# A change to a kernel

A Trainium2 kernel in Tile. Each change is traced through the code before it is run; then its result is given, and at the end why.

## The inputs

From the reference program:

~~~python
D_MODEL = 1024
BATCH = 1
SEQ = 512
DEPTH = 1
CTX_LEN = 256
GRID_W = 64
EPS = 1e-6
HG_HEADS = 4
HG_DK = 128
HG_DV = 128
HG_KDIM = HG_HEADS * HG_DK
HG_WIDTH = HG_HEADS * HG_DV
CHUNK = 32
HY_WIDTH = 512
HY_SHORT = 3
HY_EMB = 33
HY_FILTER_HIDDEN = 64
HY_FILTER_SCALE = 0.05
HY_DECAY_TARGET = 1e-2
HY_FAST_PCT = 0.3
HY_SLOW_PCT = 1.5
SPLIT_POINTS = (HG_KDIM, 2 * HG_KDIM, 3 * HG_KDIM, 3 * HG_KDIM + HG_WIDTH,
                3 * HG_KDIM + 2 * HG_WIDTH, 3 * HG_KDIM + 2 * HG_WIDTH + 3 * HY_WIDTH)
IN_WIDTH = 3 * HG_KDIM + 2 * HG_WIDTH + 3 * HY_WIDTH + 2 * D_MODEL
N_GROUPS = 4
EXPERTS_PER_GROUP = 8
TOP_K = 2
D_EXPERT = 512
kernel_name = "hybrid_hgrn2_hyena_hmoe_dit_block"
F32 = jnp.float32
~~~

## The kernel

This version passes the check below.

~~~python
import math
from contextlib import ExitStack
import concourse.bass as bass
import concourse.tile as tile
from concourse import mybir
from concourse.bass import ds
from concourse._compat import with_exitstack
F32 = mybir.dt.float32
F32R = mybir.dt.float32r
BF = mybir.dt.bfloat16
I32 = mybir.dt.int32
AF = mybir.ActivationFunctionType
OP = mybir.AluOpType
AX = mybir.AxisListType
P = 128
T = 512
NT = 4
TC = 256
D = 1024
KD = 8
H = 4
EPS = 1e-6
NE = 32
CAP = 64
NEXTRA = 15
NA = 19
NB = 23
NJ = 14
NU = 3
N8 = 9
TWO_PI_HI = 6.28125
TWO_PI_LO = 2.0 * math.pi - 6.28125
MAGIC = 12582912.0
C_ID, C_MF, C_MB, C_ONE, C_TRI, C_TOK, C_I8, C_I32, C_HALF, C_N = 0, 128, 256, 384, 512, 640, 644, 652, 684, 686
@with_exitstack
def kernel_body(ctx: ExitStack, tc: tile.TileContext, a, out, dbg=None):
    nc = tc.nc
    V, G = nc.vector, nc.gpsimd
    dbg = dbg or {}
    PSUM = bass.MemoryType.PSUM
    NOSYNC = mybir.DependencyInfo(mybir.DependencyClass.NoSync, mybir.DependencyReason.DATA)
    def dump(name, tile_ap, idx=None):
        if name in dbg:
            dst = dbg[name] if idx is None else dbg[name][idx]
            nc.sync.dma_start(dst, tile_ap)
    const = ctx.enter_context(tc.tile_pool(name="const", bufs=1))
    dram = ctx.enter_context(tc.tile_pool(name="dram", bufs=1, space=bass.MemoryType.DRAM))
    pp = ctx.enter_context(tc.tile_pool(name="pp", bufs=1, space=PSUM))
    base = ctx.enter_context(tc.tile_pool(name="base", bufs=1))
    mid = ctx.enter_context(tc.tile_pool(name="mid", bufs=1))
    front = ExitStack()
    fp = front.enter_context(tc.tile_pool(name="front", bufs=1))
    def ps_mm(shape=(P, 512)):
        return pp.tile(list(shape), F32, name="ps_mm", tag="mm", bufs=4)
    def ps_t(shape=(P, 512)):
        return pp.tile(list(shape), F32, name="ps_t", tag="t", bufs=4)
    def th(name, shape=(P, 512), dt=F32):
        return fp.tile(list(shape), dt, name=name, tag="h", bufs=NB)
    def tj(name, shape=(P, 512), dt=F32):
        return fp.tile(list(shape), dt, name=name, tag="j", bufs=NJ)
    def ta(name, shape=(P, 2, 512), dt=F32):
        return mid.tile(list(shape), dt, name=name, tag="a", bufs=NA)
    def unit(name, shape, dt=F32):
        return base.tile(list(shape), dt, name=name, tag="w8", bufs=NU)
    gate, users = [None], []
    def act(o, i, f, **kw):
        r = nc.scalar.activation(o, i, f, **kw)
        if f not in (AF.Copy, AF.Identity, AF.Square):
            users.append(r)
            if gate[0] is not None:
                tc.add_manual_dep(r.ins, gate[0].ins.name, NOSYNC, reason="activation table")
        return r
    def act_set(name):
        p = nc.scalar.preload_act_table_set(name)
        for r in users:
            tc.add_manual_dep(p.ins, r.ins.name, NOSYNC, reason="activation table")
        users.clear()
        gate[0] = p
    EXPLN, SIGM, SILU = "natural_log_exp_and_others", "sigmoid_and_others", "silu_and_others"
    def mm(o, l, r, start=True, stop=True):
        nc.tensor.matmul(o, l, r, start=start, stop=stop)
    def mm3(o, l, r, start, stop):
        mm(o, l[1], r[0], start, False)
        mm(o, l[0], r[1], False, False)
        mm(o, l[0], r[0], False, stop)
    def split(view, shape):
        hi = fp.tile(list(shape), F32R, name="wh", tag="wh", bufs=2)
        lo = fp.tile(list(shape), F32R, name="wl", tag="wl", bufs=2)
        act(hi, view, AF.Copy)
        V.tensor_sub(lo, view, hi)
        return hi, lo
    cst = const.tile([P, C_N], F32, name="cst")
    nc.sync.dma_start(cst, a["k_cst"])
    ident = cst[:, C_ID:C_ID + P]
    maskf = cst[:, C_MF:C_MF + P]
    maskb = cst[:, C_MB:C_MB + P]
    ones_m = cst[:, C_ONE:C_ONE + P]
    cT = const.tile([P, 2, KD], F32, name="cT")
    nc.scalar.dma_start(cT[:, 0, :], a["c"][0].rearrange("(p k) -> p k", k=KD))
    nc.scalar.dma_start(cT[:, 1, :], a["c_ctx"].rearrange("(p k) -> p k", k=KD))
    eps_t = const.tile([P, 1], F32, name="eps_t")
    V.memset(eps_t, EPS)
    zT = th("zT")
    nc.sync.dma_start(zT[0:33], a["k_z"])
    fw = const.tile([P, 2, 64], F32, name="fw")
    nc.scalar.dma_start(fw[0:33, 0], a["hy_filt_w1"][0])
    nc.scalar.dma_start(fw[0:64, 1], a["hy_filt_w2"][0])
    fcol = const.tile([P, 4], F32, name="fcol")
    for j, n in enumerate(("hy_filt_b1", "hy_filt_freq1", "hy_filt_b2", "hy_filt_freq2")):
        nc.scalar.dma_start(fcol[0:64, j:j + 1], a[n].rearrange("o h -> h o"))
    w3 = [th(f"w3{j}") for j in range(2)]
    for j in range(2):
        nc.scalar.dma_start(w3[j][0:64], a["hy_filt_w3"][0, :, j * 512:(j + 1) * 512])
    prow = th("prow", (P, P))
    V.memset(prow, 0.0)
    nc.scalar.dma_start(prow[0:36], a["hy_conv_w"][0].rearrange("w (n p) -> (w n) p", p=P))
    nc.scalar.dma_start(prow[36:48], a["hy_conv_b"][0].rearrange("(n p) -> n p", p=P))
    nc.scalar.dma_start(prow[48:52], a["hy_d"][0].rearrange("(n p) -> n p", p=P))
    nc.scalar.dma_start(prow[52:68], a["hgrn_lb"].rearrange("l d (h p) -> (l d h) p", p=P))
    nc.scalar.dma_start(prow[68:69], a["hgrn_norm_g"])
    n1c = const.tile([P, KD], F32, name="n1c")
    nc.scalar.dma_start(n1c, a["norm1_g"][0].rearrange("(p k) -> p k", k=KD))
    bcol = const.tile([P, 2, KD], F32, name="bcol")
    nc.scalar.dma_start(bcol, a["ada_b"][0, 0:2 * D].rearrange("(m p k) -> p m k", m=2, k=KD))
    prm = const.tile([P, P], F32, name="prm")
    pt = ps_t((P, P))
    nc.tensor.transpose(pt, prow, ident)
    V.tensor_copy(prm, pt)
    def cw(w, n):
        return prm[:, w * 12 + n:w * 12 + n + 1]
    def cb(n):
        return prm[:, 36 + n:37 + n]
    def hyd(n):
        return prm[:, 48 + n:49 + n]
    ng = prm[:, 68:69]
    xs_d = dram.tile([T, D], F32, name="xs_d")
    mrow_d = dram.tile([4, D], F32, name="mrow_d")
    tabf = [th(f"tabf{m}", (P, 2, 256)) for m in range(4)]
    for m in range(4):
        nc.sync.dma_start(tabf[m], a["k_tabf"][:, m])
    dec = [th(f"dec{m}") for m in range(4)]
    for m in range(4):
        nc.sync.dma_start(dec[m], a["k_dec"][m])
    xts = []
    for i in range(NT):
        x = ta("x", (P, D))
        nc.sync.dma_start(x, a["x"][0, i * P:(i + 1) * P, :])
        xts.append(x)
    cpos = th("cpos")
    nc.sync.dma_start(cpos, a["k_cpos"])
    rpos = [th("rpos") for i in range(NT)]
    for i in range(NT):
        nc.sync.dma_start(rpos[i], a["k_rpos"][i])
    ada_v = a["ada_w"][0].rearrange("(p k) n -> p k n", k=KD)
    w_in_v = a["w_in"][0].rearrange("(p k) n -> p k n", k=KD)
    def ada_rows(c0, ks, p):
        for k in ks:
            aw = unit("aw", (P, 2048))
            nc.sync.dma_start(aw, ada_v[:, k, c0:c0 + 2048])
            for j in range(4):
                mm(p[32 * j:32 * j + 32], ccs[:, k, :], aw[:, j * 512:(j + 1) * 512], k == 0, k == KD - 1)
    def columns2(c0, c1):
        w = unit("wi", (P, 2, KD, P))
        nc.sync.dma_start(w[:, 0], w_in_v[:, :, c0:c0 + P])
        nc.sync.dma_start(w[:, 1], w_in_v[:, :, c1:c1 + P])
        return w[:, 0], w[:, 1]
    def columns(c0):
        w = unit("wi", (P, KD, 256))
        nc.sync.dma_start(w, w_in_v[:, :, c0:c0 + 256])
        return w[:, :, 0:P], w[:, :, P:2 * P]
    ccs = const.tile([P, KD, 32], F32, name="ccs")
    V.memset(ccs, 0.0)
    act_set(SILU)
    for j in range(2):
        act(ccs[:, :, j], cT[:, j, :], AF.Silu)
    def sin_layer(ps, b, f, nm):
        x = th(nm + "a")[0:64]
        V.tensor_scalar(x, ps, fcol[0:64, b:b + 1], fcol[0:64, f:f + 1], op0=OP.add, op1=OP.mult)
        n = th(nm + "n")[0:64]
        V.tensor_scalar(n, x, 1.0 / (2.0 * math.pi), MAGIC, op0=OP.mult, op1=OP.add)
        V.tensor_scalar(n, n, MAGIC, None, op0=OP.subtract)
        V.scalar_tensor_tensor(x, n, -TWO_PI_HI, x, op0=OP.mult, op1=OP.add)
        V.scalar_tensor_tensor(x, n, -TWO_PI_LO, x, op0=OP.mult, op1=OP.add)
        V.tensor_scalar(x, x, 3.1415925, -3.1415925, op0=OP.min, op1=OP.max)
        s = th(nm + "s")[0:64]
        act(s, x, AF.Sin)
        return s
    pz = ps_t()
    mm(pz[0:64], fw[0:33, 0], zT[0:33])
    h1 = sin_layer(pz[0:64], 0, 1, "f1")
    pz = ps_t()
    mm(pz[0:64], fw[0:64, 1], h1)
    h2f = sin_layer(pz[0:64], 2, 3, "f2")
    act_set(EXPLN)
    def rstd_of(x, nm, junk, n=D):
        ss = const.tile([P, 1], F32, name=nm + "s", tag="st", bufs=8)
        act(junk, x, AF.Square, accum_out=ss)
        act(ss, ss, AF.Ln, scale=1.0 / n, bias=eps_t)
        r = const.tile([P, 1], F32, name=nm + "r", tag="st", bufs=8)
        act(r, ss, AF.Exp, scale=-0.5)
        return r
    for i, x in enumerate(xts):
        V.tensor_add(x[:, 0:512], x[:, 0:512], rpos[i])
        G.tensor_add(x[:, 512:1024], x[:, 512:1024], cpos)
        nc.scalar.dma_start(xs_d[i * P:(i + 1) * P, :], x)
        r = rstd_of(x, "x", th("junk", (P, D), BF))
        act(x, x, AF.Copy, scale=r)
    pada = ps_t()
    ada_rows(0, range(KD), pada)
    mr = th("mr")
    V.tensor_copy(mr, pada)
    pc = ps_t((P, KD, 2, 2))
    idv = ident.rearrange("p (x b) -> p x b", b=64)
    for k in range(KD):
        for hh in range(2):
            mm(pc[64 * hh:64 * hh + 64, k], mr[:, k::8], idv[:, :, 32 * hh:32 * hh + 2])
    mc = const.tile([P, KD, 2, 2], F32, name="mc")
    V.tensor_copy(mc, pc)
    gc = const.tile([P, 2, KD], F32, name="gc")
    sc = const.tile([P, 2, KD], F32, name="sc")
    for j in range(2):
        V.tensor_add(sc[:, j, :], mc[:, :, 0, j], bcol[:, 0, :])
        V.tensor_add(gc[:, j, :], mc[:, :, 1, j], bcol[:, 1, :])
        V.scalar_tensor_tensor(gc[:, j, :], gc[:, j, :], 1.0, n1c, op0=OP.add, op1=OP.mult)
    def norm_T(tiles, j, dst):
        n = len(tiles)
        for k in range(KD):
            p = (ps_mm if k % 2 and n == NT else ps_t)((P, n * P))
            for i, x in enumerate(tiles):
                nc.tensor.transpose(p[:, i * P:(i + 1) * P], x[:, k::8], ident)
            h = th("hraw", (P, n * P))
            V.tensor_scalar(h, p, gc[:, j, k:k + 1], sc[:, j, k:k + 1], op0=OP.mult, op1=OP.add)
            hi, lo = dst(k)
            act(hi, h, AF.Copy)
            (G if k % 2 else V).tensor_sub(lo, h, hi)
    hT = [ta("hT", dt=F32R) for k in range(KD)]
    norm_T(xts, 0, lambda k: (hT[k][:, 0], hT[k][:, 1]))
    hp, hm = [], []
    for m in range(4):
        f = th(f"hf{m}")
        b = th(f"hb{m}")
        for j, dst in ((0, f), (1, b)):
            ph = ps_t()
            mm(ph, h2f[:, m * P:(m + 1) * P], w3[j][0:64])
            V.tensor_mul(dst, ph, dec[m])
        if m == 0:
            V.memset(b[0:1], 0.0)
        s = th(f"hp{m}")
        G.tensor_add(s, f, b)
        G.tensor_sub(b, f, b)
        hp.append(s)
        hm.append(b)
    def dft(b, srcs_c, srcs_s, new):
        r = []
        for cs, src in ((0, srcs_c), (2, srcs_s)):
            p2 = []
            for par in range(2):
                p = ps_t()
                for aa in range(2):
                    mm(p, tabf[cs + par][:, aa, b * P:(b + 1) * P], src[par * 2 + aa], aa == 0, aa == 1)
                p2.append(p)
            o = th("dto")
            act(o, p2[1], AF.Copy)
            x, y = new()
            V.tensor_add(x, p2[0], o)
            if cs == 0:
                V.tensor_sub(y, p2[0], o)
            else:
                V.tensor_sub(y, o, p2[0])
            r += [x, y]
        return r
    def new_a():
        t = ta("spec")
        return t[:, 0], t[:, 1]
    kf = [dft(b, hp, hm, new_a) for b in range(2)]
    def proj(w, with_ctx=False):
        hi, lo = split(w, (P, KD, P))
        p = ps_mm()
        for k in range(KD):
            mm3(p, (hi[:, k], lo[:, k]), (hT[k][:, 0], hT[k][:, 1]), k == 0, k == KD - 1)
        if not with_ctx:
            return p
        q = ps_mm((P, TC))
        for k in range(KD):
            mm3(q, (hi[:, k], lo[:, k]), (hcT[k // 2][:, k % 2, 0], hcT[k // 2][:, k % 2, 1]), k == 0, k == KD - 1)
        return p, q
    def conv3(u, p, n):
        act(u, p, AF.Identity, scale=cw(1, n), bias=cb(n))
        V.scalar_tensor_tensor(u[:, 1:T], p[:, 0:T - 1], cw(0, n), u[:, 1:T], op0=OP.mult, op1=OP.add)
        V.scalar_tensor_tensor(u[:, 0:T - 1], p[:, 1:T], cw(2, n), u[:, 0:T - 1], op0=OP.mult, op1=OP.add)
    def norm_ctx():
        cts = []
        for i in range(2):
            x = ta("xc", (P, D))
            nc.scalar.dma_start(x, a["ctx"][0, i * P:(i + 1) * P, :])
            r = rstd_of(x, "x", th("junk", (P, D), BF))
            act(x, x, AF.Copy, scale=r)
            cts.append(x)
        hcT = [ta("hcT", (P, 2, 2, TC), F32R) for k in range(KD // 2)]
        norm_T(cts, 1, lambda k: (hcT[k // 2][:, k % 2, 0], hcT[k // 2][:, k % 2, 1]))
        return hcT
    ut2 = [ta("u") for j in range(2)]
    u = [ut2[j // 2][:, j % 2] for j in range(4)]
    for j in range(4):
        wv, w1 = columns2(2560 + P * j, 3072 + P * j)
        conv3(u[j], proj(wv), j)
        x1 = tj("x1")
        conv3(x1, proj(w1), 4 + j)
        G.tensor_mul(u[j], u[j], x1)
        if j == 0:
            hcT = norm_ctx()
        c0 = 2048 + 2048 * (j // 2)
        if j % 2 == 0:
            brow = tj("brow")
            G.memset(brow, 0.0)
            nc.scalar.dma_start(brow[0:128:32], a["ada_b"][0, c0:c0 + 2048].rearrange("(j n) -> j n", n=512))
            pada = ps_t()
        ada_rows(c0, range(4 * (j % 2), 4 * (j % 2) + 4), pada)
        if j % 2 == 1:
            mr = tj("mr")
            V.tensor_add(mr, pada, brow)
            nc.scalar.dma_start(mrow_d.rearrange("m (j n) -> (m j) n", n=512)[2 * j - 2:2 * j + 2], mr[0:128:32])
    ut = []
    for m in range(4):
        par, aa = divmod(m, 2)
        p = ps_t()
        for j in range(4):
            nc.tensor.transpose(p[:, j * P:(j + 1) * P], u[j][:, 256 * aa + par:256 * aa + 256:2], ident)
        x = th(f"ut{m}")
        act(x, p, AF.Copy)
        ut.append(x)
    Y = []
    for b in range(2):
        re0, re1, s0, s1 = dft(b, ut, ut, lambda: (th("dx"), th("dy")))
        kr0, kr1, ks0, ks1 = kf[b]
        pr = []
        for re, s, kr, ks in ((re0, s0, kr0, ks0), (re1, s1, kr1, ks1)):
            t = th("yt")
            V.tensor_mul(t, s, ks)
            yr = th("yr")
            V.tensor_mul(yr, re, kr)
            V.tensor_sub(yr, yr, t)
            G.tensor_mul(s, s, kr)
            V.tensor_mul(re, re, ks)
            V.tensor_add(re, re, s)
            pr.append((yr, re))
        (yr0, ys0), (yr1, ys1) = pr
        A, B, C, Dd = (th(f"Y{n}{b}") for n in range(4))
        V.tensor_add(A, yr0, yr1)
        V.tensor_sub(B, yr0, yr1)
        G.tensor_sub(C, ys0, ys1)
        G.tensor_add(Dd, ys0, ys1)
        Y.append((A, B, C, Dd))
    tabi = [th(f"tabi{m}", (P, 2, 256)) for m in range(4)]
    for m in range(4):
        nc.scalar.dma_start(tabi[m], a["k_tabi"][:, m])
    x02 = [ta("x0") for j in range(2)]
    x0 = [x02[j // 2][:, j % 2] for j in range(4)]
    for j in range(0, 4, 2):
        for n, w in enumerate(columns(3584 + P * j)):
            conv3(x0[j + n], proj(w), 8 + j + n)
    yb = []
    for j in range(4):
        p = ps_t((P, 2, 256))
        js = slice(j * P, (j + 1) * P)
        for par in range(2):
            n = 0
            for b in range(2):
                for y, tb in ((Y[b][par], par), (Y[b][2 + par], 2 + par)):
                    mm(p[:, par], y[:, js], tabi[tb][:, b, :], n == 0, n == 3)
                    n += 1
        t = th("ybt")
        V.scalar_tensor_tensor(t.rearrange("c (q r) -> c r q", r=2), u[j].rearrange("c (q r) -> c r q", r=2),
                               hyd(j), p, op0=OP.mult, op1=OP.add)
        V.tensor_mul(t, t, x0[j])
        dump("y_b", t, j)
        hl = ta("yb", dt=F32R)
        act(hl[:, 0], t, AF.Copy)
        G.tensor_sub(hl[:, 1], t, hl[:, 0])
        yb.append((hl[:, 0], hl[:, 1]))
    lbc = const.tile([P, 3, 8], F32, name="lbc")
    mx = const.tile([P, 8], F32, name="lbm")
    V.tensor_max(mx, prm[:, 52:60], prm[:, 60:68])
    e01 = const.tile([P, 2, 8], F32, name="lbe")
    V.tensor_sub(e01[:, 0], prm[:, 52:60], mx)
    V.tensor_sub(e01[:, 1], prm[:, 60:68], mx)
    act(e01, e01, AF.Exp)
    V.tensor_add(lbc[:, 2], e01[:, 0], e01[:, 1])
    V.reciprocal(lbc[:, 2], lbc[:, 2])
    V.tensor_mul(lbc[:, 0], e01[:, 0], lbc[:, 2])
    V.tensor_scalar(lbc[:, 1], lbc[:, 0], -1.0, 1.0, op0=OP.mult, op1=OP.add)
    def lb(d, h):
        return lbc[:, 0, d * 4 + h:d * 4 + h + 1]
    def oml(d, h):
        return lbc[:, 1, d * 4 + h:d * 4 + h + 1]
    smask = fp.tile([P, T + 32], F32, name="smask")
    V.memset(smask, 1.0)
    V.memset(smask[:, 0:T:32], 0.0)
    one_c = smask[:, 1:2]
    Z, ZC, VB, VC, Q, S = {}, {}, {}, {}, {}, {}
    def proj_head(h):
        ws = columns2(512 + P * h, 1024 + P * h)
        ZC[h] = tj("zc", (P, 2, TC))
        for d in range(2):
            p, q = proj(ws[d], True)
            Z[d, h] = tj("z")
            act(Z[d, h], p, AF.Copy)
            V.tensor_copy(ZC[h][:, d], q)
        wv, wq = columns2(1536 + P * h, P * h)
        p, q = proj(wv, True)
        vT = tj("vT")
        act(vT, p, AF.Copy)
        vcT = tj("vcT", (P, TC))
        V.tensor_copy(vcT, q)
        VB[h] = tj("vb", (P, 4, P))
        p = ps_mm((P, 4, P))
        for b in range(4):
            nc.tensor.transpose(p[:, b], vT[:, b * P:(b + 1) * P], ident)
        act(VB[h], p, AF.Copy)
        VC[h] = tj("vc", (P, 2, P))
        p = ps_mm((P, 2, P))
        for b in range(2):
            nc.tensor.transpose(p[:, b], vcT[:, b * P:(b + 1) * P], ident)
        V.tensor_copy(VC[h], p)
        p = proj(wq)
        Q[h] = tj("q")
        act(Q[h], p, AF.Copy)
    def sig_head(h):
        act_set(SIGM)
        sgc = th("sgc", (P, 2, TC))
        act(sgc, ZC[h], AF.Sigmoid)
        act(ZC[h], ZC[h], AF.Sigmoid, scale=-1.0)
        sg = []
        for d in range(2):
            sg.append(th("sg"))
            act(sg[d], Z[d, h], AF.Sigmoid)
            act(Z[d, h], Z[d, h], AF.Sigmoid, scale=-1.0)
        act_set(EXPLN)
        for d in range(2):
            act(sgc[:, d], sgc[:, d], AF.Ln, scale=oml(d, h), bias=lb(d, h))
            act(sg[d], sg[d], AF.Ln, scale=oml(d, h), bias=lb(d, h))
        return sgc, sg
    AT = [fp.tile([P, 4, P], F32, name=f"AT{i}") for i in range(2)]
    for x in AT:
        G.memset(x, 0.0)
    S2 = {}
    def ctx_state(d, h, lf):
        if d == 0:
            S2[h] = ta("S", (P, 2, 4, P))
        r = th("cr", (P, TC))
        if d == 0:
            V.memset(r[:, TC - 1:TC], 0.0)
            V.tensor_tensor_scan(r[:, 0:TC - 1][:, ::-1], one_c.to_broadcast([P, TC - 1]), lf[:, 1:TC][:, ::-1], 0.0,
                                 op0=OP.mult, op1=OP.add)
        else:
            V.memset(r[:, 0:1], 0.0)
            V.tensor_tensor_scan(r[:, 1:TC], one_c.to_broadcast([P, TC - 1]), lf[:, 0:TC - 1], 0.0,
                                 op0=OP.mult, op1=OP.add)
        act(r, r, AF.Exp)
        V.scalar_tensor_tensor(r, ZC[h][:, d], oml(d, h), r, op0=OP.mult, op1=OP.mult)
        p = ps_t((P, TC))
        for b in range(2):
            nc.tensor.transpose(p[:, b * P:(b + 1) * P], r[:, b * P:(b + 1) * P], ident)
        kt = th("ckt", (P, TC))
        act(kt, p, AF.Copy)
        s = S2[h][:, d]
        S[d, h] = s
        p = ps_t((P, P))
        for b in range(2):
            mm(p, kt[:, b * P:(b + 1) * P], VC[h][:, b], b == 0, b == 1)
        V.tensor_copy(s[:, 0 if d == 0 else 3, :], p)
    def r4(x):
        return x.rearrange("p (b l c) -> p b l c", l=4, c=32)
    def r16(x):
        return x.rearrange("p (j c) -> p j c", c=32)
    def gla(d, h, lf):
        kk, q = Z[d, h], Q[h]
        c = th("c")
        if d == 0:
            V.tensor_tensor_scan(c, smask[:, 0:T], lf, 0.0, op0=OP.mult, op1=OP.add)
            mid, end = 16, 31
        else:
            V.tensor_tensor_scan(c[:, ::-1], smask[:, 1:T + 1][:, ::-1], lf[:, ::-1], 0.0, op0=OP.mult, op1=OP.add)
            mid, end = 15, 0
        c16 = r16(c)
        Qp = th("Qp")
        V.tensor_sub(r16(Qp), c16, c16[:, :, mid:mid + 1].to_broadcast([P, 16, 32]))
        Ke = th("Ke")
        V.tensor_sub(r16(Ke), c16[:, :, end:end + 1].to_broadcast([P, 16, 32]), c16)
        E = const.tile([P, 4, 4], F32, name="E", tag="E", bufs=2)
        act(E, c[:, end::32].rearrange("p (b l) -> p b l", l=4), AF.Exp)
        Kp = th("Kp")
        act(Kp, Qp, AF.Exp, scale=-1.0)
        act(Qp, Qp, AF.Exp)
        act(Ke, Ke, AF.Exp)
        Qe = c
        act(Qe, c, AF.Exp)
        V.tensor_mul(Qp, Qp, q)
        V.scalar_tensor_tensor(Kp, kk, oml(d, h), Kp, op0=OP.mult, op1=OP.mult)
        V.tensor_mul(Qe, Qe, q)
        V.scalar_tensor_tensor(Ke, kk, oml(d, h), Ke, op0=OP.mult, op1=OP.mult)
        F = const.tile([P, 4, 16], F32, name="F", tag="F", bufs=2)
        G.memset(F, 1.0)
        G.tensor_copy(F[:, :, 1], E[:, :, 0])
        G.tensor_mul(F[:, :, 2], E[:, :, 0], E[:, :, 1])
        G.tensor_mul(F[:, :, 3], F[:, :, 2], E[:, :, 2])
        G.tensor_copy(F[:, :, 6], E[:, :, 3])
        G.tensor_mul(F[:, :, 5], E[:, :, 2], E[:, :, 3])
        G.tensor_mul(F[:, :, 4], F[:, :, 5], E[:, :, 1])
        G.tensor_mul(F[:, :, 8], F[:, :, 2], F[:, :, 5])
        e1, e2 = E[:, :, 1], E[:, :, 2]
        if d == 0:
            G.tensor_copy(F[:, :, 10], e1)
            G.tensor_mul(F[:, :, 11], e1, e2)
            G.tensor_copy(F[:, :, 13], e2)
            up, dn = F[:, :, 0:4], F[:, :, 4:8]
        else:
            G.tensor_mul(F[:, :, 9], e1, e2)
            G.tensor_copy(F[:, :, 10], e2)
            G.tensor_copy(F[:, :, 12], e1)
            up, dn = F[:, :, 4:8], F[:, :, 0:4]
        fa, fb = F[:, :, 9:12], F[:, :, 12:14]
        KU = th("KU")
        G.tensor_mul(r4(KU), r4(Ke), dn[:, :, :, None].to_broadcast([P, 4, 4, 32]))
        Za = th("Za")[:, 0:384].rearrange("p (b l c) -> p b l c", l=3, c=32)
        sa = slice(1, 4) if d == 0 else slice(0, 3)
        G.tensor_mul(Za, r4(Qe)[:, :, sa], fa[:, :, :, None].to_broadcast([P, 4, 3, 32]))
        Zb = th("Zb")[:, 0:256].rearrange("p (b l c) -> p b l c", l=2, c=32)
        sb = slice(2, 4) if d == 0 else slice(0, 2)
        G.tensor_mul(Zb, r4(Qe)[:, :, sb], fb[:, :, :, None].to_broadcast([P, 4, 2, 32]))
        Zi = th("Zi")
        G.tensor_mul(r4(Zi), r4(Qe), up[:, :, :, None].to_broadcast([P, 4, 4, 32]))
        bs = (0, 1, 2) if d == 0 else (3, 2, 1)
        pk = ps_t((P, 3, P))
        for n, b in enumerate(bs):
            nc.tensor.transpose(pk[:, n], KU[:, b * P:(b + 1) * P], ident)
        kut = th("kut")[:, 0:384].rearrange("p (b c) -> p b c", c=P)
        act(kut, pk, AF.Copy)
        pu = ps_t((P, 3, P))
        for n, b in enumerate(bs):
            mm(pu[:, n], kut[:, n], VB[h][:, b])
        s = S[d, h]
        for n, b in enumerate(bs):
            nb = b + 1 if d == 0 else b - 1
            V.scalar_tensor_tensor(s[:, nb], s[:, b], F[:, b, 8:9], pu[:, n], op0=OP.mult, op1=OP.add)
        ps = ps_t((P, 4, P))
        for b in range(4):
            for i in range(4):
                k = slice(b * P + 32 * i, b * P + 32 * i + 32)
                o = ps[32 * i:32 * i + 32, b]
                mm(o[:, 32 * i:32 * i + 32], Kp[:, k], Qp[:, k])
                if d == 0:
                    if i == 0:
                        mm(o[:, 32:128], Ke[:, k], Za[:, b])
                    elif i == 1:
                        mm(o[:, 64:128], Ke[:, k], Zb[:, b])
                    elif i == 2:
                        mm(o[:, 96:128], Ke[:, k], Qe[:, b * P + 96:b * P + 128])
                else:
                    if i == 3:
                        mm(o[:, 0:96], Ke[:, k], Za[:, b])
                    elif i == 2:
                        mm(o[:, 0:64], Ke[:, k], Zb[:, b])
                    elif i == 1:
                        mm(o[:, 0:32], Ke[:, k], Qe[:, b * P:b * P + 32])
        at = AT[d]
        for i in range(4):
            pr = slice(32 * i, 32 * i + 32)
            ts = slice(32 * i, P) if d == 0 else slice(0, 32 * i + 32)
            n = ts.stop - ts.start
            m = (maskf if d == 0 else maskb)[pr, ts]
            V.tensor_mul(at[pr, :, ts], ps[pr, :, ts], m[:, None, :].to_broadcast([32, 4, n]))
        return at, Zi
    def core(h, sgc, sg):
        for d in range(2):
            ctx_state(d, h, sgc[:, d])
        atf, zf = gla(0, h, sg[0])
        atb, zb = gla(1, h, sg[1])
        po = ps_t()
        for b in range(4):
            o = po[:, b * P:(b + 1) * P]
            v = VB[h][:, b]
            mm(o, v, atf[:, b], True, False)
            mm(o, v, atb[:, b], False, False)
            mm(o, S[0, h][:, b], zf[:, b * P:(b + 1) * P], False, False)
            mm(o, S[1, h][:, b], zb[:, b * P:(b + 1) * P], False, True)
        ot = th("ot")
        V.tensor_scalar(ot, po, ng, None, op0=OP.mult)
        sq = th("sq")
        act(sq, po, AF.Square)
        pm = ps_t()
        mm(pm, ones_m, sq)
        V.tensor_copy(sq, pm)
        return ot, sq
    def readout(ot, sq):
        act(sq, sq, AF.Ln, bias=eps_t)
        act(sq, sq, AF.Exp, scale=-0.5)
        V.tensor_mul(ot, ot, sq)
        return ot
    O = {}
    late = None
    proj_head(0)
    for h in range(4):
        r = sig_head(h)
        if late is not None:
            O[h - 1] = readout(*late)
        late = core(h, *r)
        if h < 3:
            proj_head(h + 1)
    wp_v = [a[n][0].rearrange("(k p) n -> p k n", p=P) for n in ("w_proj_a", "w_proj_b")]
    def branch_cols(j, c0):
        w = unit("wp", (P, 4, 512))
        nc.sync.dma_start(w, wp_v[j][:, :, c0:c0 + 512])
        return [w[:, :, i * P:(i + 1) * P] for i in range(4)]
    def branch(w, y):
        hi, lo = split(w, (P, 4, P))
        p = ps_mm()
        for k in range(4):
            mm3(p, (hi[:, k], lo[:, k]), y[k], k == 0, k == 3)
        return p
    gr = []
    for c in range(2):
        for w in columns(2048 + 256 * c):
            x = tj("g")
            act(x, proj(w), AF.Copy)
            gr.append(x)
    gb, pb = [], []
    for n in range(8):
        if n % 4 == 0:
            wb = branch_cols(1, n * P)
        x = tj("pb")
        V.tensor_copy(x, branch(wb[n % 4], yb))
        pb.append(x)
        if n % 2 == 0:
            wg = columns(5120 + n * P)
        x = tj("gb")
        act(x, proj(wg[n % 2]), AF.Copy)
        gb.append(x)
    O[3] = readout(*late)
    act_set(SIGM)
    ya = []
    for h in range(4):
        s = th("sgg")
        act(s, gr[h], AF.Sigmoid)
        G.tensor_mul(s, s, gr[h])
        V.tensor_mul(s, s, O[h])
        dump("y_a", s, h)
        hl = ta("ya", dt=F32R)
        act(hl[:, 0], s, AF.Copy)
        G.tensor_sub(hl[:, 1], s, hl[:, 0])
        ya.append((hl[:, 0], hl[:, 1]))
    mix = []
    for n in range(8):
        if n % 2 == 0:
            wg = columns(4096 + n * P)
        if n % 4 == 0:
            wa = branch_cols(0, n * P)
        act(gb[n], gb[n], AF.Sigmoid)
        G.tensor_mul(gb[n], gb[n], pb[n])
        e = tj("ga")
        act(e, proj(wg[n % 2]), AF.Sigmoid)
        V.tensor_mul(e, e, branch(wa[n % 4], ya))
        G.tensor_add(e, e, gb[n])
        dump("mixed", e, n)
        hl = ta("mix", dt=F32R)
        act(hl[:, 0], e, AF.Copy)
        V.tensor_sub(hl[:, 1], e, hl[:, 0])
        mix.append((hl[:, 0], hl[:, 1]))
    act_set(EXPLN)
    front.close()
    post = ctx.enter_context(tc.tile_pool(name="post", bufs=1, reuse_waits="tile"))
    def pt_(name, shape, tag=None, bufs=1, dt=F32):
        return post.tile(list(shape), dt, name=name, tag=tag or name, bufs=bufs)
    def unit2(name, shape, dt=F32):
        return post.tile(list(shape), dt, name=name, tag="v8", bufs=N8)
    rows_v = [mrow_d[m:m + 1, :].to_broadcast([P, D]) for m in range(4)]
    bcu = [unit2("bcu", (P, 2, D)) for j in range(2)]
    gt1, n2b, s2b, g2b = bcu[0][:, 0], bcu[0][:, 1], bcu[1][:, 0], bcu[1][:, 1]
    nc.scalar.dma_start(gt1, rows_v[0])
    nc.scalar.dma_start(s2b, rows_v[1])
    nc.scalar.dma_start(g2b, rows_v[2])
    nc.scalar.dma_start(n2b, a["norm2_g"].to_broadcast([P, D]))
    V.scalar_tensor_tensor(g2b, g2b, 1.0, n2b, op0=OP.add, op1=OP.mult)
    wr = pt_("wr", (P, KD, 36))
    nc.scalar.dma_start(wr[:, :, 0:4], a["moe_router_g_w"][0].rearrange("(p k) g -> p k g", k=KD))
    for g in range(4):
        nc.scalar.dma_start(wr[:, :, 4 + 8 * g:12 + 8 * g], a["moe_router_e_w"][0, g].rearrange("(p k) e -> p k e", k=KD))
    rb = pt_("rb", (P, 36))
    nc.scalar.dma_start(rb[:, 0:4], a["moe_router_g_b"].to_broadcast([P, 4]))
    nc.scalar.dma_start(rb[:, 4:36], a["moe_router_e_b"].rearrange("o g e -> o (g e)").to_broadcast([P, 32]))
    w_out_v = a["w_out"][0].rearrange("(k p) d -> p k d", p=P)
    def out_half(hf):
        r = []
        for kk in range(2):
            w = unit("wo", (P, 4, 512))
            nc.sync.dma_start(w, w_out_v[:, 4 * kk:4 * kk + 4, hf * 512:(hf + 1) * 512])
            for k in range(4):
                if hf == 0:
                    hl = ta("wo", dt=F32R)
                elif k % 2 == 0:
                    hl2 = unit2("wo", (P, 2, 2, 512), F32R)
                    hl = hl2[:, 0]
                else:
                    hl = hl2[:, 1]
                act(hl[:, 0], w[:, k], AF.Copy)
                V.tensor_sub(hl[:, 1], w[:, k], hl[:, 0])
                r.append((hl[:, 0], hl[:, 1]))
        return r
    xacc = []
    for i in range(NT):
        x = ta("xacc", (P, D))
        nc.scalar.dma_start(x, xs_d[i * P:(i + 1) * P, :])
        xacc.append(x)
    def out_proj(i, hf, wo):
        p = ps_mm()
        for k in range(KD):
            mm3(p, tuple(m[:, i * P:(i + 1) * P] for m in mix[k]), wo[k], k == 0, k == KD - 1)
        hs = slice(hf * 512, (hf + 1) * 512)
        t = pt_("wt", (P, 512), "hid", 2)
        V.tensor_mul(t, p, gt1[:, hs])
        G.tensor_add(xacc[i][:, hs], xacc[i][:, hs], t)
    wo = out_half(0)
    for i in range(NT):
        out_proj(i, 0, wo)
    wo = out_half(1)
    L = pt_("L", (P, NT, 36))
    hh2 = []
    for i in range(NT):
        out_proj(i, 1, wo)
        x = xacc[i]
        h = ta("h2", (P, D))
        hh2.append(h)
        dump("x_new", x, i)
        r = rstd_of(x, "x", h)
        V.scalar_tensor_tensor(h, x, r, g2b, op0=OP.mult, op1=OP.mult)
        V.tensor_add(h, h, s2b)
        dump("h2", h, i)
        hT2 = ta("hT2", (P, KD, P))
        for k in range(0, KD, 4):
            p = ps_t((P, 4, P))
            for j in range(4):
                nc.tensor.transpose(p[:, j], h[:, k + j::8], ident)
            act(hT2[:, k:k + 4], p, AF.Copy)
        p = ps_t((P, 36))
        for k in range(KD):
            mm(p, hT2[:, k], wr[:, k], k == 0, k == KD - 1)
        V.tensor_add(L[:, i], p, rb)
    dump("L", L)
    gt2 = ta("gt2", (P, D))
    nc.scalar.dma_start(gt2, rows_v[3])
    i8 = cst[:, C_I8:C_I8 + 8]
    i32 = cst[:, C_I32:C_I32 + 32]
    def rt(name, shape, dt=F32):
        return pt_(name, [P] + list(shape), dt=dt)
    tri_b = rt("tri_b", (P,), BF)
    V.tensor_copy(tri_b, cst[:, C_TRI:C_TRI + P])
    one_b = rt("one_b", (P,), BF)
    V.memset(one_b, 1.0)
    iota = rt("iota", (T,))
    G.iota(iota, pattern=[[1, T]], base=1, channel_multiplier=0, allow_small_or_imprecise_dtypes=True)
    def first_max(x, n, nm):
        m = rt(nm + "m", (NT,))
        V.tensor_reduce(m, x, axis=AX.X, op=OP.max)
        v = rt(nm + "v", (NT, n))
        V.tensor_tensor(v, x, m[:, :, None].to_broadcast([P, NT, n]), op=OP.is_ge)
        V.scalar_tensor_tensor(v, v, -8.0, i8[:, None, 0:n].to_broadcast([P, NT, n]), op0=OP.mult, op1=OP.add)
        mi = rt(nm + "i", (NT,))
        V.tensor_reduce(mi, v, axis=AX.X, op=OP.min)
        oh = rt(nm + "o", (NT, n))
        V.tensor_tensor(oh, v, mi[:, :, None].to_broadcast([P, NT, n]), op=OP.is_equal)
        return oh, m
    ohg, gm = first_max(L[:, :, 0:4], 4, "rg")
    le = L[:, :, 4:36].rearrange("p t (g e) -> p t g e", g=4)
    prod = rt("prod", (NT, 4, 8))
    V.tensor_tensor(prod, le, ohg[:, :, :, None].to_broadcast([P, NT, 4, 8]), op=OP.mult)
    el = rt("el", (NT, 8))
    V.tensor_reduce(el, prod.rearrange("p t g e -> p t e g"), axis=AX.X, op=OP.add)
    oh1, m1 = first_max(el, 8, "r1")
    el2 = rt("el2", (NT, 8))
    V.scalar_tensor_tensor(el2, oh1, -1e30, el, op0=OP.mult, op1=OP.add)
    oh2, m2 = first_max(el2, 8, "r2")
    A2 = rt("A2", (NT, 4, 8), BF)
    A1 = rt("A1", (NT, 4, 8), BF)
    A = rt("A", (NT, NE), BF)
    ohgb = ohg[:, :, :, None].to_broadcast([P, NT, 4, 8])
    V.tensor_tensor(A1, ohgb, oh1[:, :, None, :].to_broadcast([P, NT, 4, 8]), op=OP.mult)
    V.tensor_tensor(A2, ohgb, oh2[:, :, None, :].to_broadcast([P, NT, 4, 8]), op=OP.mult)
    A1f, A2f = (x.rearrange("p t g e -> p t (g e)") for x in (A1, A2))
    V.tensor_add(A, A1f, A2f)
    pre = rt("pre", (NT + 1, NE), BF)
    V.memset(pre[:, 0], 0.0)
    for i in range(NT):
        V.tensor_add(pre[:, i + 1], pre[:, i], A[:, i])
    pq = ps_t((P, NT + 1, NE))
    mm(pq[:, 0:NT], tri_b, A, True, False)
    mm(pq[:, 0:NT], one_b, pre[:, 0:NT], False, True)
    mm(pq[:, NT], one_b, pre[:, NT], True, True)
    place = rt("place", (NT, NE))
    V.scalar_tensor_tensor(place, pq[:, 0:NT], 1.0, A, op0=OP.add, op1=OP.mult)
    cnt = rt("cnt", (NE,))
    V.tensor_copy(cnt, pq[:, NT])
    eg = rt("eg", (NT, 4))
    V.tensor_tensor(eg, L[:, :, 0:4], gm[:, :, None].to_broadcast([P, NT, 4]), op=OP.subtract)
    act(eg, eg, AF.Exp)
    ptop = rt("ptop", (NT,))
    V.tensor_reduce(ptop, eg, axis=AX.X, op=OP.add)
    V.reciprocal(ptop, ptop)
    W = rt("W", (2, NT))
    V.tensor_sub(W[:, 1], m2, m1)
    act(W[:, 1], W[:, 1], AF.Exp)
    V.tensor_scalar(W[:, 0], W[:, 1], 1.0, None, op0=OP.add)
    V.reciprocal(W[:, 0], W[:, 0])
    V.tensor_mul(W[:, 0], W[:, 0], ptop)
    V.tensor_mul(W[:, 1], W[:, 0], W[:, 1])
    aux = rt("aux", (NT, NE, 2))
    V.tensor_copy(aux[:, :, :, 0], cst[:, C_TOK:C_TOK + 4][:, :, None].to_broadcast([P, NT, NE]))
    t1 = rt("wt1", (NT, NE))
    V.tensor_tensor(t1, A1f, W[:, 0][:, :, None].to_broadcast([P, NT, NE]), op=OP.mult)
    t2 = rt("wt2", (NT, NE))
    V.tensor_tensor(t2, A2f, W[:, 1][:, :, None].to_broadcast([P, NT, NE]), op=OP.mult)
    V.tensor_add(aux[:, :, :, 1], t1, t2)
    xo = rt("xo", (3, NE))
    V.tensor_scalar(xo[:, 0], cnt, float(CAP), None, op0=OP.is_gt)
    for m in range(2, T // CAP):
        V.scalar_tensor_tensor(xo[:, 0], cnt, float(m * CAP), xo[:, 0], op0=OP.is_gt, op1=OP.add)
    V.tensor_tensor_scan(xo[:, 2], one_b[:, 0:NE], xo[:, 0], 0.0, op0=OP.mult, op1=OP.add)
    V.tensor_sub(xo[:, 1], xo[:, 2], xo[:, 0])
    act_set(SILU)
    wsrc = [a["moe_w_gate"][0].rearrange("g j (p k) f -> (g j) p k f", k=8),
            a["moe_w_up"][0].rearrange("g j (p k) f -> (g j) p k f", k=8),
            a["moe_w_down"][0].rearrange("g j (p k) d -> (g j) p k d", k=4)]
    wd_k = a["moe_w_down"][0].rearrange("g j (k p) d -> (g j) p k d", p=P)
    ring = [0]
    def load(u, e):
        r = []
        for half in range(2):
            k = 4 if u < 2 else 2
            new = unit if ring[0] % (NU + N8) < NU else unit2
            ring[0] += 1
            w = new("ew", (P, k, 2048 // k))
            ks = slice(k * half, k * half + k)
            if isinstance(e, int):
                nc.sync.dma_start(w, wsrc[u][e][:, ks])
            else:
                src = wd_k if u == 2 else wsrc[u]
                nc.sync.dma_start(w, src[ds(e, 1)].rearrange("o p k f -> (o p) k f")[:, ks])
            r.append(w)
        return r
    def one_hot(pl, n):
        oh = pt_("oh", (P, NT, 2, CAP), "oh", 2)
        V.tensor_tensor(oh[:, :, 0:n], iota[:, None, None, 0:CAP].to_broadcast([P, NT, n, CAP]),
                        pl[:, :, :, None].to_broadcast([P, NT, n, CAP]), op=OP.is_equal)
        return oh
    def slot_info(oh, sel, auxs):
        p = ps_t((P, 2))
        for hh in range(2):
            for i in range(NT):
                mm(p[64 * hh:64 * hh + 64], oh[:, i, sel[hh]], auxs[hh][:, i, :], i == 0, i == NT - 1)
        si = pt_("si", (P, 4), "si", 2)
        V.tensor_copy(si[:, 0:2], p)
        return si
    def spread(si, half=None):
        o = pt_("ohw", (P, T), "ohw", 2, F32R)
        if half is None:
            V.tensor_scalar(o, iota, si[:, 0:1], None, op0=OP.is_equal)
        else:
            V.tensor_scalar(o, iota, si[:, 0:1], half, op0=OP.is_equal, op1=OP.mult)
        return o
    def gather(oh, n):
        xg = ta("xg", (P, KD, P))
        for k in range(0, KD, 4):
            p = ps_t((P, 4, P))
            for j in range(4):
                for i in range(NT):
                    mm(p[:, j, 0:n * CAP], hh2[i][:, k + j::8], oh[:, i, 0:n].rearrange("p a b -> p (a b)"),
                       i == 0, i == NT - 1)
            if k == 0:
                act(xg[:, k:k + 4, 0:n * CAP], p[:, :, 0:n * CAP], AF.Copy)
            else:
                V.tensor_copy(xg[:, k:k + 4, 0:n * CAP], p[:, :, 0:n * CAP])
        return xg
    def pair(j):
        es = (2 * j, 2 * j + 1)
        oh = one_hot(place[:, :, 2 * j:2 * j + 2], 2)
        xg = gather(oh, 2)
        si = slot_info(oh, (0, 1), [aux[:, :, e] for e in es])
        ow = spread(si)
        gu = []
        for u in range(2):
            w = [load(u, e) for e in es]
            p = ps_mm()
            for k in range(KD):
                for hh in range(2):
                    mm(p[64 * hh:64 * hh + 64], xg[:, k, 64 * hh:64 * hh + 64], w[hh][k // 4][:, k % 4],
                       k == 0, k == KD - 1)
            gu.append(p)
        hd = pt_("hd", (P, 512), "hid", 2)
        act(hd, gu[0], AF.Silu)
        V.tensor_mul(hd, hd, gu[1])
        p = ps_t((P, 4, P))
        for k in range(4):
            nc.tensor.transpose(p[:, k], hd[:, k::4], ident)
        hT = pt_("hT", (P, 4, P), "hT", 2)
        act(hT, p, AF.Copy)
        w = [load(2, e) for e in es]
        py = [ps_mm() for hf in range(2)]
        for k in range(4):
            for hf in range(2):
                for hh in range(2):
                    mm(py[hf][64 * hh:64 * hh + 64], hT[:, k, 64 * hh:64 * hh + 64],
                       w[hh][k // 2][:, k % 2, hf * 512:(hf + 1) * 512], k == 0, k == 3)
        yf, yh, yl = ta("y"), ta("yh", dt=F32R), ta("yl", dt=F32R)
        for hf in range(2):
            V.scalar_tensor_tensor(yf[:, hf], py[hf], si[:, 1:2], gt2[:, hf * 512:(hf + 1) * 512],
                                   op0=OP.mult, op1=OP.mult)
            act(yh[:, hf], yf[:, hf], AF.Copy)
            G.tensor_sub(yl[:, hf], yf[:, hf], yh[:, hf])
        for i in range(NT):
            for hf in range(2):
                p = ps_t()
                mm(p, ow[:, i * P:(i + 1) * P], yl[:, hf], True, False)
                mm(p, ow[:, i * P:(i + 1) * P], yh[:, hf], False, True)
                xs = xacc[i][:, hf * 512:(hf + 1) * 512]
                V.tensor_add(xs, xs, p)
    def extra(n):
        q = pt_("q", (P, 3, NE), "xq", 1)
        V.tensor_scalar(q[:, 0], xo[:, 1], n, None, op0=OP.is_le)
        V.scalar_tensor_tensor(q[:, 0], xo[:, 2], n, q[:, 0], op0=OP.is_gt, op1=OP.mult)
        s = pt_("s", (P, 4), "xs", 1)
        V.scalar_tensor_tensor(q[:, 1], q[:, 0], 1.0, i32, op0=OP.mult, op1=OP.mult, accum_out=s[:, 0:1])
        V.tensor_scalar(q[:, 1], xo[:, 1], n, -1.0, op0=OP.subtract, op1=OP.add)
        V.scalar_tensor_tensor(q[:, 2], q[:, 1], float(CAP), q[:, 0], op0=OP.mult, op1=OP.mult, accum_out=s[:, 1:2])
        ei = pt_("ei", (P, 1), "ei", 1, I32)
        V.tensor_copy(ei, s[:, 0:1])
        e = nc.values_load(ei[0:1, 0:1], engines=[mybir.EngineType.SP], min_val=0, max_val=NE - 1)
        t = pt_("t", (P, NT, NE), "xt", 1)
        au = pt_("au", (P, NT, 2), "xau", 1)
        pl = pt_("pl", (P, NT, 1), "xpl", 1)
        qb = q[:, 0][:, None, :].to_broadcast([P, NT, NE])
        V.tensor_copy(au[:, :, 0], aux[:, :, 0, 0])
        V.tensor_tensor(t, aux[:, :, :, 1], qb, op=OP.mult)
        V.tensor_reduce(au[:, :, 1], t, axis=AX.X, op=OP.add)
        V.tensor_tensor(t, place, qb, op=OP.mult)
        V.tensor_reduce(pl[:, :, 0], t, axis=AX.X, op=OP.add)
        V.tensor_scalar(pl, pl, s[:, 1:2], None, op0=OP.add)
        oh = one_hot(pl, 1)
        xg = gather(oh, 1)
        si = slot_info(oh, (0, 0), [au, au])
        ow = [spread(si, cst[:, C_HALF + hf:C_HALF + hf + 1]) for hf in range(2)]
        gu = []
        for u in range(2):
            w = load(u, e)
            p = ps_mm((P, 256))
            for k in range(KD):
                for hh in range(2):
                    mm(p[64 * hh:64 * hh + 64], xg[:, k, 0:CAP], w[k // 4][:, k % 4, 256 * hh:256 * hh + 256],
                       k == 0, k == KD - 1)
            gu.append(p)
        hd = pt_("hd", (P, 256), "hid", 2)
        act(hd, gu[0], AF.Silu)
        V.tensor_mul(hd, hd, gu[1])
        p = ps_t((P, 2, 2, CAP))
        for k in range(2):
            nc.tensor.transpose(p[:, k], hd[:, k * P:(k + 1) * P], ident)
        hT = pt_("hT", (P, 2, 2, CAP), "hT", 2)
        act(hT, p, AF.Copy)
        w = load(2, e)
        py = ps_mm()
        for k in range(4):
            for hf in range(2):
                mm(py[64 * hf:64 * hf + 64], hT[:, k % 2, k // 2], w[k // 2][:, k % 2, hf * 512:(hf + 1) * 512],
                   k == 0, k == 3)
        yf, yh, yl = ta("y"), ta("yh", dt=F32R), ta("yl", dt=F32R)
        y = yf[:, 0]
        for hf in range(2):
            r = slice(64 * hf, 64 * hf + 64)
            V.scalar_tensor_tensor(y[r], py[r], si[r, 1:2], gt2[r, hf * 512:(hf + 1) * 512], op0=OP.mult, op1=OP.mult)
        act(yh[:, 0], y, AF.Copy)
        G.tensor_sub(yl[:, 0], y, yh[:, 0])
        for i in range(NT):
            for hf in range(2):
                p = ps_t()
                mm(p, ow[hf][:, i * P:(i + 1) * P], yl[:, 0], True, False)
                mm(p, ow[hf][:, i * P:(i + 1) * P], yh[:, 0], False, True)
                xs = xacc[i][:, hf * 512:(hf + 1) * 512]
                V.tensor_add(xs, xs, p)
    nx = rt("nx", (1,))
    V.memset(nx, 0.0)
    for j in range(NE // 2):
        pair(j)
        if j == 7:
            extra(nx)
    nxi = rt("nxi", (1,), I32)
    V.tensor_copy(nxi, xo[:, 2, NE - 1:NE])
    rv = nc.values_load(nxi[0:1, 0:1], min_val=0, max_val=NEXTRA)
    with tc.If(rv > 1):
        with tc.For_i(1, NEXTRA + 1, 1):
            V.tensor_scalar(nx, nx, 1.0, None, op0=OP.add)
            extra(nx)
    fg = ta("fg", (P, D))
    nc.scalar.dma_start(fg, a["final_norm_g"][None, :].to_broadcast([P, D]))
    act_set(EXPLN)
    for i in range(NT):
        o = hh2[i]
        r = rstd_of(xacc[i], "f", o)
        V.scalar_tensor_tensor(o, xacc[i], r, fg, op0=OP.mult, op1=OP.mult)
        nc.sync.dma_start(out[0, i * P:(i + 1) * P], o)
_INS = ['x', 'c', 'ctx', 'c_ctx', 'ada_w', 'ada_b', 'norm1_g', 'norm2_g', 'w_in', 'hgrn_lb', 'hgrn_norm_g',
        'hy_conv_w', 'hy_conv_b', 'hy_filt_w1', 'hy_filt_b1', 'hy_filt_freq1', 'hy_filt_w2', 'hy_filt_b2',
        'hy_filt_freq2', 'hy_filt_w3', 'hy_d', 'w_proj_a', 'w_proj_b', 'w_out', 'moe_router_g_w',
        'moe_router_g_b', 'moe_router_e_w', 'moe_router_e_b', 'moe_w_gate', 'moe_w_up', 'moe_w_down',
        'final_norm_g']
def constants():
    import numpy as np
    f = np.float32
    p = np.arange(P)
    cst = np.zeros((P, C_N), f)
    cst[:, C_ID:C_ID + P] = np.eye(P)
    cst[:, C_MF:C_MF + P] = p[:, None] <= p[None, :]
    cst[:, C_MB:C_MB + P] = p[:, None] >= p[None, :]
    cst[:, C_ONE:C_ONE + P] = 1.0 / P
    cst[:, C_TRI:C_TRI + P] = p[:, None] < p[None, :]
    cst[:, C_TOK:C_TOK + 4] = np.arange(4)[None, :] * P + p[:, None] + 1
    cst[:, C_I32:C_I32 + 32] = np.arange(32)[None, :]
    cst[:, C_HALF] = p < 64
    cst[:, C_HALF + 1] = p >= 64
    cst[:, C_I8:C_I8 + 8] = np.arange(8)[None, :]
    q = D // 4
    om = (f(1.0) / np.power(f(10000.0), np.arange(q, dtype=f) / f(q), dtype=f)).astype(f)
    def emb(n):
        g = (np.arange(n, dtype=f)[:, None] * om[None, :]).astype(np.float64)
        return np.concatenate([np.sin(g), np.cos(g)], axis=1).astype(f)
    t = np.arange(T)
    rpos = emb(T // 64)[t // 64].reshape(NT, P, 512)
    cpos = emb(64)[p % 64]
    order = np.concatenate([2 * np.arange(256), 2 * np.arange(256) + 1])
    tl = np.linspace(0.0, 1.0, T, dtype=f)
    bands = 16
    ang = ((f(2.0 * math.pi) * np.arange(T, dtype=f) / f(T))[:, None]
           * np.linspace(1e-4, bands - 1, bands, dtype=f)[None, :]).astype(np.float64)
    z = np.concatenate([tl[:, None], np.cos(ang), -np.sin(ang)], axis=1).astype(f)
    z = np.ascontiguousarray(z[order].T)
    dl = np.abs(np.linspace(math.log(1e-2) / 1.5, math.log(1e-2) / 0.3, 512, dtype=f))
    dec = np.exp((-tl[:, None] * dl[None, :]).astype(np.float64)).astype(f)[order].reshape(4, P, 512)
    fr = (2 * np.arange(256) + 1)[:, None]
    te = 2 * np.arange(256)[None, :]
    th = [((fr * (te + s)) % 2048) * (np.pi / 1024.0) for s in (0, 1)]
    mats = [np.cos(th[0]), np.cos(th[1]), np.sin(th[0]), np.sin(th[1])]
    tabf = np.stack([m.T.reshape(2, P, 256).transpose(1, 0, 2) for m in mats], axis=1).astype(f)
    tabi = np.stack([(m / 512.0).reshape(2, P, 256).transpose(1, 0, 2) for m in mats], axis=1).astype(f)
    return {k: np.ascontiguousarray(v) for k, v in
            dict(k_cst=cst, k_rpos=rpos, k_cpos=cpos, k_z=z, k_dec=dec, k_tabf=tabf, k_tabi=tabi).items()}
def build(nc, inputs, dbg_shapes=None):
    import numpy as _np
    arrays, aps = {}, {}
    for name in _INS:
        arrays[f"in_{name}_dram"] = _np.ascontiguousarray(inputs[name])
    for name, v in constants().items():
        arrays[f"in_{name}_dram"] = v
    for key, v in arrays.items():
        aps[key[3:-5]] = nc.dram_tensor(key, v.shape, mybir.dt.from_np(v.dtype), kind="ExternalInput").ap()
    out = nc.dram_tensor("out_0_dram", (1, T, D), F32, kind="ExternalOutput").ap()
    dbg = {k: nc.dram_tensor(f"dbg_{k}", s, F32, kind="ExternalOutput").ap() for k, s in (dbg_shapes or {}).items()}
    with tile.TileContext(nc) as tc:
        kernel_body(tc, aps, out, dbg)
    return arrays
def kernel(**inputs):
    import concourse.bacc as _bacc
    from concourse.bass_utils import run_bass_kernel_spmd as _run
    nc = _bacc.Bacc("TRN2", target_bir_lowering=False, num_devices=1)
    arrays = build(nc, inputs)
    r = _run(nc, [arrays], core_ids=[0])
    return r.results[0]["out_0_dram"]
~~~

## The check

Each version is built for the chip and then run in the instruction-level simulator with its race detector on. The run must end, and the outputs must be finite and agree with the reference within bounds. A version can fail by a data race, a semaphore race, a deadlock, NaN or inf, wrong values, a read of memory that it has not written, or a refusal by the build. The simulator fills memory that was never written with NaN and refuses most reads of bytes that still belong to an earlier tile. Tile gives a tile its slot at its first write; tiles of one tag take their slots in the order in which the code first writes them, while other ready work may be reordered; a deadlock over slots is found when the kernel is built.

## Change 1, to the kernel above

~~~diff
--- before.py
+++ after.py
@@ -831,20 +831,23 @@
             a["moe_w_down"][0].rearrange("g j (p k) d -> (g j) p k d", k=4)]
     wd_k = a["moe_w_down"][0].rearrange("g j (k p) d -> (g j) p k d", p=P)
     ring = [0]
-    def load(u, e):
-        r = []
+    def fetch(u, e, half):
+        k = 4 if u < 2 else 2
+        new = unit if ring[0] % (NU + N8) < NU else unit2
+        ring[0] += 1
+        w = new("ew", (P, k, 2048 // k))
+        ks = slice(k * half, k * half + k)
+        if isinstance(e, int):
+            nc.sync.dma_start(w, wsrc[u][e][:, ks])
+        else:
+            src = wd_k if u == 2 else wsrc[u]
+            nc.sync.dma_start(w, src[ds(e, 1)].rearrange("o p k f -> (o p) k f")[:, ks])
+        return w
+    def load2(u, es):
+        r = [[], []]
         for half in range(2):
-            k = 4 if u < 2 else 2
-            new = unit if ring[0] % (NU + N8) < NU else unit2
-            ring[0] += 1
-            w = new("ew", (P, k, 2048 // k))
-            ks = slice(k * half, k * half + k)
-            if isinstance(e, int):
-                nc.sync.dma_start(w, wsrc[u][e][:, ks])
-            else:
-                src = wd_k if u == 2 else wsrc[u]
-                nc.sync.dma_start(w, src[ds(e, 1)].rearrange("o p k f -> (o p) k f")[:, ks])
-            r.append(w)
+            for hh in range(2):
+                r[hh].append(fetch(u, es[hh], half))
         return r
     def one_hot(pl, n):
         oh = pt_("oh", (P, NT, 2, CAP), "oh", 2)
@@ -856,7 +859,7 @@
         for hh in range(2):
             for i in range(NT):
                 mm(p[64 * hh:64 * hh + 64], oh[:, i, sel[hh]], auxs[hh][:, i, :], i == 0, i == NT - 1)
-        si = pt_("si", (P, 4), "si", 2)
+        si = pt_("si", (P, 4), "si", 4)
         V.tensor_copy(si[:, 0:2], p)
         return si
     def spread(si, half=None):
@@ -879,15 +882,14 @@
             else:
                 V.tensor_copy(xg[:, k:k + 4, 0:n * CAP], p[:, :, 0:n * CAP])
         return xg
-    def pair(j):
-        es = (2 * j, 2 * j + 1)
+    def prepare(j):
         oh = one_hot(place[:, :, 2 * j:2 * j + 2], 2)
         xg = gather(oh, 2)
-        si = slot_info(oh, (0, 1), [aux[:, :, e] for e in es])
-        ow = spread(si)
+        return xg, slot_info(oh, (0, 1), [aux[:, :, 2 * j], aux[:, :, 2 * j + 1]])
+    def hidden(j, xg):
         gu = []
         for u in range(2):
-            w = [load(u, e) for e in es]
+            w = load2(u, (2 * j, 2 * j + 1))
             p = ps_mm()
             for k in range(KD):
                 for hh in range(2):
@@ -897,12 +899,16 @@
         hd = pt_("hd", (P, 512), "hid", 2)
         act(hd, gu[0], AF.Silu)
         V.tensor_mul(hd, hd, gu[1])
+        return hd
+    def turn(hd):
         p = ps_t((P, 4, P))
         for k in range(4):
             nc.tensor.transpose(p[:, k], hd[:, k::4], ident)
         hT = pt_("hT", (P, 4, P), "hT", 2)
         act(hT, p, AF.Copy)
-        w = [load(2, e) for e in es]
+        return hT
+    def down(j, hT, si):
+        w = load2(2, (2 * j, 2 * j + 1))
         py = [ps_mm() for hf in range(2)]
         for k in range(4):
             for hf in range(2):
@@ -915,6 +921,8 @@
                                    op0=OP.mult, op1=OP.mult)
             act(yh[:, hf], yf[:, hf], AF.Copy)
             G.tensor_sub(yl[:, hf], yf[:, hf], yh[:, hf])
+        return spread(si), yh, yl
+    def add_back(ow, yh, yl):
         for i in range(NT):
             for hf in range(2):
                 p = ps_t()
@@ -949,7 +957,7 @@
         ow = [spread(si, cst[:, C_HALF + hf:C_HALF + hf + 1]) for hf in range(2)]
         gu = []
         for u in range(2):
-            w = load(u, e)
+            w = [fetch(u, e, half) for half in range(2)]
             p = ps_mm((P, 256))
             for k in range(KD):
                 for hh in range(2):
@@ -964,7 +972,7 @@
             nc.tensor.transpose(p[:, k], hd[:, k * P:(k + 1) * P], ident)
         hT = pt_("hT", (P, 2, 2, CAP), "hT", 2)
         act(hT, p, AF.Copy)
-        w = load(2, e)
+        w = [fetch(2, e, half) for half in range(2)]
         py = ps_mm()
         for k in range(4):
             for hf in range(2):
@@ -986,10 +994,23 @@
                 V.tensor_add(xs, xs, p)
     nx = rt("nx", (1,))
     V.memset(nx, 0.0)
+    xg, si = prepare(0)
+    hd = hidden(0, xg)
+    y = None
     for j in range(NE // 2):
-        pair(j)
+        if j < NE // 2 - 1:
+            xg, si2 = prepare(j + 1)
+        hT = turn(hd)
+        if y is not None:
+            add_back(*y)
+        y = down(j, hT, si)
+        if j < NE // 2 - 1:
+            hd, si = hidden(j + 1, xg), si2
         if j == 7:
+            add_back(*y)
+            y = None
             extra(nx)
+    add_back(*y)
     nxi = rt("nxi", (1,), I32)
     V.tensor_copy(nxi, xo[:, 2, NE - 1:NE])
     rv = nc.values_load(nxi[0:1, 0:1], min_val=0, max_val=NEXTRA)
~~~

### Trace

1. Hunks in order.
 - `load(u, e)` becomes `fetch(u, e, half)`, one tile per call, plus `load2(u, es)`, which fetches half 0 of both experts and then half 1 of both. Tags w8 (3 slots) and v8 (9 slots), counter `ring`.
 - `si` grows from 2 to 4 slots.
 - `pair` is cut into `prepare` (tags oh, a, si, PSUM t), `hidden` (w8/v8, PSUM mm, hid), `turn` (PSUM t, hT), `down` (w8/v8, mm, a, ohw) and `add_back` (PSUM t, `xacc`).
 - `extra` builds `w` from two `fetch` calls, twice.
 - The driver loop becomes a software pipeline: `prepare(j+1)`, `turn`, `add_back` of the previous pair, `down(j)`, `hidden(j+1)`, with a flush and `extra(nx)` at j == 7 and a flush after the loop.

2. Weight indexing. Is each half under the index its reader uses? `r[hh].append(fetch(u, es[hh], half))` gives `r[hh][0]` = half 0 and `r[hh][1]` = half 1. `hidden` reads `w[hh][k // 4][:, k % 4]`: k = 0..3 takes half 0, rows 0..3; k = 4..7 takes half 1, where `ks = slice(4, 8)`. `down` reads `w[hh][k // 2][:, k % 2...]` with k = 2 per tile and `ks` = 0:2 or 2:4. Both match. `extra` reads `w[k // 4]` and `w[k // 2]` from a two-element list; its `e` is no int, so the `ds(e, 1)` branch is taken, with `wd_k` for u == 2. No call to `load` remains. Closed.

3. Weight slots. Is there a group whose tiles exceed a tag? hidden(0) uses ring 0..7: 0,1,2 in w8, 3..7 in v8. Its first group of four is consumed before the second in program order. down(0) uses ring 8..11, all v8. hidden(1) uses 12..19, so w8 again for three. A group holds at most three w8 tiles against 3 slots, or four v8 tiles against 9. After hidden(8) the ring stands at 108 − 4 = 104: eight downs (0..7) give 32, nine hiddens (0..8) give 72, total 104, residue 8. `extra` takes 104..109, residues 8..11, 0, 1. down(8) takes residues 2,3,4,5. Every group has its last reader before any later group's first write in code order, so no slot waits on a reader placed behind the write. The two `bcu` tiles of v8 are last read in `out_proj` and the norm, before the experts.

4. Tag a, 19 slots. Held through the experts: `xacc` 4, `hh2` 4, `gt2` 1, so 9. `mix`, `wo` and `hT2` have their last readers before the loop. In a middle trip, j = 3: xg(4) is written in `prepare(4)`; yh(2), yl(2) are still held until `add_back`; then down(3) writes yf, yh, yl; xg(4) is read by hidden(4). Even counting all together this is 1 + 2 + 3 = 6, under the 10 left. At j = 7 the flush reads yh(7), yl(7), then `extra` takes xg, yf, yh, yl. It fits.

5. Tag si. si(j) must survive `prepare(j+1)`, since `down(j, hT, si)` reads it for the `scalar_tensor_tensor` and for `spread(si)`. Two live ones, si(j) and si(j+1). At j = 7, `hd, si = hidden(8, xg), si2` leaves si(8) live while `extra` writes its own: two again. Four slots hold that.

6. Tag hid, 2 slots. hd(j) is read by `turn` before hidden(j+1) writes hd(j+1). The tight place is j = 7: hd(8) is already written and is read only at `turn` in trip 8, while `extra` writes its own `hd`. Does this leave `extra` without a slot? hd(7) was read by `turn` at the start of trip 7, so one slot is held by hd(8) and the other is free. `extra`'s hd has its transposes inside `extra`. The `For_i` runs after the last `turn`, with no `hd` pending. Closed.

7. Tags ohw, hT, oh. ow(j) is written at the end of `down(j)` and read in the next trip's `add_back`, before down(j+1) writes another. `extra` needs both ohw slots at once: ow(7) would block one, but `add_back(*y)` stands before `extra(nx)`. With that flush, both prior tiles have their readers earlier in code. `hT` is written by `turn` and read by `down` in the same trip. `oh` is used up within `prepare`.

8. PSUM. Tag mm has 4 banks: py(j) pair, then gu(j+1) pair, each read by Vector or Scalar instructions just after. Tag t: gather takes two, `slot_info` one, `turn` one, `add_back` eight in sequence, each read by `V.tensor_add`. No t tile stays unread across a stage boundary. Each matmul group keeps its start flag, and the two 64-row halves lie in different quadrants, which the Trainium skill's PSUM page calls independent. The new neighbours on TensorE are in other tiles, and two live tiles never share a bank, so no group's first matmul lands in the bank of a new neighbour that is still live. Readers on other engines are ordered through tile dependencies.

9. Loop values. First trip: `xg, si2 = prepare(1)`, `turn` takes hd(0), y is None so no add, y = down(0, hT, si(0)), then hidden(1). j = 7: `add_back` of pair 6, down(7), hidden(8), add 7, `y = None`, extra. j = 8: no add at the top, y = down(8). j = 14: `prepare(15)`, hidden(15). j = 15: no prepare, `turn` reads hd(15), add 14, down(15, hT, si(15)); after the loop `add_back(*y)` adds 15 before the `If`. Every pair is added exactly once, in the order 0..7, extra, 8..15, the same order as before. `nx` is 0 in the first `extra` and is raised only later.

10. Names. The driver assigns `hT`, `y`, `hd`, `xg`, `si` in the body of the kernel function. `proj` closes over `hT`, the list of normalised inputs; could it meet the new tile? All `proj` calls come before `front.close()`. `add_back`, `down` and `turn` use parameters or locals. `hidden` and `down` no longer name `es` outside their tuples. Nothing is unbound.

11. Space after `front` closes, bytes per partition, rounded to 32: base 3·8192 = 24576; mid 19·4096 = 77824; const 6368; post: v8 73728, the big pairs oh, ohw, hT, hid 16384, all other post tiles about 11424 before the change, sum 101536 plus `si` old 64. That gives 210368; two more `si` slots of 32 bytes give 210432. The Trainium skill's SBUF page gives about 208 KiB usable, leaving about 2,400. It fits.

12. Ordering of dynamic loads on SP. `values_load` in `extra` now follows hidden(8)'s eight fetches in code. Could those fetches wait on something behind them? They need at most slots whose readers are matmuls of hidden(7) and down(7), none of which needs `ei`. `ei` itself depends only on Vector work over `xo`, `nx` and `i32`. No cycle. The table set stays SILU for both `Silu` uses; Copy is outside the gate.

13. Weighing. No operand shape, engine or dtype changed. The riskiest new access is `extra` taking both ohw slots and one hid slot in mid-pipeline; `add_back(*y)` before `extra(nx)` closes the first, and `turn(hd)` ahead of `hidden(j + 1, xg)` the second. Program order satisfies every tag's count, so a slot cycle is not expected. The forecast is a pass.

Verdict before the run: it passes the check (chance of passing: 93 in 100).

### Result

The version passed the check.

## Why change 1 passed

A near version deadlocked:

~~~text
DeadlockException: Deadlock detected!
Tile ohw_6235 (needed by I-6236, InstTensorScalarPtr from kernel.py::870) is waiting for a slot of tag 'ohw' (without tag= or offset=, a tile's tag is its name) of pool 'post' (bufs=2); all of that tag's slots are held by ohw_6100, ohw_6233.
Tile oh_6697 (needed by I-6698, InstTensorTensor from kernel.py::854) is waiting for a slot of tag 'oh' (without tag= or offset=, a tile's tag is its name) of pool 'post' (bufs=2); all of that tag's slots are held by oh_6339, oh_6518.
[cut]
~~~

From that version to this one:

~~~diff
--- before.py
+++ after.py
@@ -1008,4 +1008,6 @@
             hd, si = hidden(j + 1, xg), si2
         if j == 7:
+            add_back(*y)
+            y = None
             extra(nx)
     add_back(*y)
~~~

The easiest place to break was `ohw`, which has two slots. `down(j, ...)` ends in `return spread(si), yh, yl`, so that mask stays live until the next trip's `add_back`. `extra` needs two masks at once: `ow = [spread(si, cst[:, C_HALF + hf:C_HALF + hf + 1]) for hf in range(2)]`. At j == 7 the inserted `add_back(*y)` puts the matmuls that read pair 7's mask before `extra(nx)` in code, and `y = None` keeps trip 8 from adding it again.

The near version lacks those two lines. Its message has `ohw_6235` waiting while `ohw_6100` and `ohw_6233` hold both slots. Likely `ohw_6100` is pair 7's mask, read only by trip 8's `add_back`, and `ohw_6233` is `extra`'s first mask, read only at `extra`'s end, after the second is written. Neither can be released. The wait on `oh_6697` is likely a consequence: a later `prepare` held up behind the blocked work.

The rule comes from the check's text and the message: tiles of one tag are first written in code order, and a slot stays held until its tile's readers are done. The build found the cycle, so the near version gave no program.

On a chip. No chip run of this version is shown, and a pass in the simulator leaves that open.

The trace in hindsight. The forecast was right. Step 7 decided it: "`extra` needs both ohw slots at once: ow(7) would block one", closed by `add_back(*y)` before `extra(nx)`. The near version's message confirms that count. Recounted: ring 32 + 72 = 104 before `extra`; `a` tiles 9 held and 6 pipelined against 19; space 210432 against about 212,800, leaving about 2,400. The pass settles, for this build and the simulated inputs, the slot doubts over `hid`, `si`, `a` and the weight tags, and the doubt in step 12 over the SP queue. The trace rested on no left-out line.

To carry over. When a loop is software-pipelined, count at each irregular call inside it, such as `extra` here, the tiles of each tag still waiting for a deferred reader plus those the call holds at once, against that tag's `bufs`.
